# Tail of the mixing phase: placement of the last sample unit's values, in-place high/low split of the mixed activations, and PSUM tags of the output projection

A Trainium2 kernel in Tile, reviewed for correctness before it was run.

## The reference

~~~python
import math
import jax, jax.numpy as jnp
from jax import lax
import numpy as np
D_MODEL = 1024
BATCH = 1
SEQ = 1024
DEPTH = 1
DEC_BATCH = 1
DEC_SEQ = 64
PAST_LEN = 1024
CHUNK = 64
Q_BLOCK = 128
HEAD_DIM = 64
DIFF_HEADS = 4
SB_HEADS = 8
DIFF_WIDTH = DIFF_HEADS * 2 * HEAD_DIM
SB_WIDTH = SB_HEADS * HEAD_DIM
MIX_WIDTH = DIFF_WIDTH + SB_WIDTH
IN_WIDTH = 3 * MIX_WIDTH
D_FF = 4 * D_MODEL
EPS = 1e-6
NEG = -1e30
kernel_name = 'hymba_diff_stickbreaking_streaming_step'
def rmsnorm(x, g):
    xf = x.astype(jnp.float32)
    y = xf * lax.rsqrt(jnp.mean(xf * xf, axis=-1, keepdims=True) + EPS)
    return (y * g.astype(jnp.float32)).astype(x.dtype)
def alibi_slopes():
    return jnp.asarray(2.0 ** (-8.0 * np.arange(1, DIFF_HEADS + 1) / DIFF_HEADS), dtype=jnp.float32)
def lambda_init(layer):
    return 0.8 - 0.6 * math.exp(-0.3 * layer)
def modulate(c, w_ada, b_ada):
    m = jax.nn.silu(c) @ w_ada + b_ada
    return jnp.split(m[:, None, :], 6, axis=-1)
def split_proj(u):
    b, t, _ = u.shape
    cuts = [DIFF_WIDTH, 2 * DIFF_WIDTH, 3 * DIFF_WIDTH, 3 * DIFF_WIDTH + SB_WIDTH, 3 * DIFF_WIDTH + 2 * SB_WIDTH]
    qd, kd, vd, qs, ks, vs = jnp.split(u, cuts, axis=-1)
    qd = qd.reshape(b, t, DIFF_HEADS, 2, HEAD_DIM)
    kd = kd.reshape(b, t, DIFF_HEADS, 2 * HEAD_DIM)
    vd = vd.reshape(b, t, DIFF_HEADS, 2 * HEAD_DIM)
    qs = qs.reshape(b, t, SB_HEADS, HEAD_DIM)
    ks = ks.reshape(b, t, SB_HEADS, HEAD_DIM)
    vs = vs.reshape(b, t, SB_HEADS, HEAD_DIM)
    return qd, kd, vd, qs, ks, vs
def mix_queries(qd, qs, q_pos, kd, vd, ks, vs, k_pos, lam, subln_g, lam_init):
    f32 = jnp.float32
    b, tk = kd.shape[0], kd.shape[1]
    tq = qd.shape[1]
    scale = HEAD_DIM ** -0.5
    kd2 = kd.reshape(b, tk, DIFF_HEADS, 2, HEAD_DIM)
    s = jnp.einsum('bqhmd,bkhmd->bhmqk', qd.astype(f32), kd2.astype(f32)) * scale
    dist = jnp.abs(q_pos[:, None] - k_pos[None, :]).astype(f32)
    s = s - alibi_slopes()[None, :, None, None, None] * dist
    visible = (k_pos[None, :] // CHUNK) <= (q_pos[:, None] // CHUNK)
    p = jax.nn.softmax(jnp.where(visible, s, NEG), axis=-1)
    a = p[:, :, 0] - lam * p[:, :, 1]
    od = jnp.einsum('bhqk,bkhe->bqhe', a, vd.astype(f32))
    od = rmsnorm(od, subln_g) * (1.0 - lam_init)
    z = jnp.einsum('bqhd,bkhd->bhqk', qs.astype(f32), ks.astype(f32)) * scale
    earlier = k_pos[None, :] < q_pos[:, None]
    log_keep = jnp.where(earlier, jax.nn.log_sigmoid(-z), 0.0)
    between = lax.cumsum(log_keep, axis=3, reverse=True) - log_keep
    w = jnp.where(earlier, jnp.exp(jax.nn.log_sigmoid(z) + between), 0.0)
    osb = jnp.einsum('bhqk,bkhd->bqhd', w, vs.astype(f32))
    return jnp.concatenate([od.reshape(b, tq, DIFF_WIDTH), osb.reshape(b, tq, SB_WIDTH)], axis=-1)
def prompt_mix(qd, kd, vd, qs, ks, vs, lam, subln_g, lam_init):
    b, s = qd.shape[0], qd.shape[1]
    nblk = s // Q_BLOCK
    k_pos = jnp.arange(s)
    qd_blocks = qd.reshape(b, nblk, Q_BLOCK, DIFF_HEADS, 2, HEAD_DIM).swapaxes(0, 1)
    qs_blocks = qs.reshape(b, nblk, Q_BLOCK, SB_HEADS, HEAD_DIM).swapaxes(0, 1)
    def blk(args):
        i, qd_b, qs_b = args
        q_pos = i * Q_BLOCK + jnp.arange(Q_BLOCK)
        return mix_queries(qd_b, qs_b, q_pos, kd, vd, ks, vs, k_pos, lam, subln_g, lam_init)
    out = lax.map(blk, (jnp.arange(nblk), qd_blocks, qs_blocks))
    return out.swapaxes(0, 1).reshape(b, s, MIX_WIDTH)
def sample_mix(qd, kd, vd, qs, ks, vs, ck_d, cv_d, ck_s, cv_s, lam, subln_g, lam_init):
    past, t = ck_d.shape[1], qd.shape[1]
    q_pos = past + jnp.arange(t)
    k_pos = jnp.arange(past + t)
    kd_all = jnp.concatenate([ck_d.astype(kd.dtype), kd], axis=1)
    vd_all = jnp.concatenate([cv_d.astype(vd.dtype), vd], axis=1)
    ks_all = jnp.concatenate([ck_s.astype(ks.dtype), ks], axis=1)
    vs_all = jnp.concatenate([cv_s.astype(vs.dtype), vs], axis=1)
    return mix_queries(qd, qs, q_pos, kd_all, vd_all, ks_all, vs_all, k_pos, lam, subln_g, lam_init)
def pre(x, g, shift, scale):
    return rmsnorm(x, g) * (1.0 + scale) + shift
def post_add(x, y, g, gate):
    return x + gate * rmsnorm(y, g)
def ffn(h, w_up, w_down):
    return jnp.square(jax.nn.relu(h @ w_up)) @ w_down
def setup_inputs(seed: int = 0) -> dict:
    key = jax.random.key(seed)
    ks = jax.random.split(key, 24)
    f32 = jnp.float32
    nrm = lambda k, shape, s: jax.random.normal(k, shape, f32) * s
    gain = lambda k, shape: 1.0 + 0.1 * jax.random.normal(k, shape, f32)
    return {
        'x_prompt': nrm(ks[0], (BATCH, SEQ, D_MODEL), 1.0),
        'x_sample': nrm(ks[1], (DEC_BATCH, DEC_SEQ, D_MODEL), 1.0),
        'c_prompt': nrm(ks[2], (BATCH, D_MODEL), 1.0),
        'c_sample': nrm(ks[3], (DEC_BATCH, D_MODEL), 1.0),
        'cache_diff_k': nrm(ks[4], (DEPTH, DEC_BATCH, PAST_LEN, DIFF_HEADS, 2 * HEAD_DIM), 1.0),
        'cache_diff_v': nrm(ks[5], (DEPTH, DEC_BATCH, PAST_LEN, DIFF_HEADS, 2 * HEAD_DIM), 1.0),
        'cache_sb_k': nrm(ks[6], (DEPTH, DEC_BATCH, PAST_LEN, SB_HEADS, HEAD_DIM), 1.0),
        'cache_sb_v': nrm(ks[7], (DEPTH, DEC_BATCH, PAST_LEN, SB_HEADS, HEAD_DIM), 1.0),
        'w_ada': nrm(ks[8], (DEPTH, D_MODEL, 6 * D_MODEL), 0.2 * D_MODEL ** -0.5),
        'b_ada': nrm(ks[9], (DEPTH, 6 * D_MODEL), 0.02),
        'g_pre_mix': gain(ks[10], (DEPTH, D_MODEL)),
        'g_post_mix': gain(ks[11], (DEPTH, D_MODEL)),
        'w_in': nrm(ks[12], (DEPTH, D_MODEL, IN_WIDTH), D_MODEL ** -0.5),
        'lambda_q1': nrm(ks[13], (DEPTH, HEAD_DIM), 0.1),
        'lambda_k1': nrm(ks[14], (DEPTH, HEAD_DIM), 0.1),
        'lambda_q2': nrm(ks[15], (DEPTH, HEAD_DIM), 0.1),
        'lambda_k2': nrm(ks[16], (DEPTH, HEAD_DIM), 0.1),
        'diff_subln_g': gain(ks[17], (DEPTH, 2 * HEAD_DIM)),
        'w_out': nrm(ks[18], (DEPTH, MIX_WIDTH, D_MODEL), MIX_WIDTH ** -0.5),
        'g_pre_ffn': gain(ks[19], (DEPTH, D_MODEL)),
        'g_post_ffn': gain(ks[20], (DEPTH, D_MODEL)),
        'w_up': nrm(ks[21], (DEPTH, D_MODEL, D_FF), D_MODEL ** -0.5),
        'w_down': nrm(ks[22], (DEPTH, D_FF, D_MODEL), D_FF ** -0.5),
    }
def reference(x_prompt, x_sample, c_prompt, c_sample, cache_diff_k, cache_diff_v, cache_sb_k, cache_sb_v,
              w_ada, b_ada, g_pre_mix, g_post_mix, w_in, lambda_q1, lambda_k1, lambda_q2, lambda_k2,
              diff_subln_g, w_out, g_pre_ffn, g_post_ffn, w_up, w_down):
    hp, hs = x_prompt, x_sample
    dkp, dvp, skp, svp, dks, dvs, sks, svs = [], [], [], [], [], [], [], []
    for l in range(DEPTH):
        lam_init = lambda_init(l)
        f32 = jnp.float32
        lam = (jnp.exp(jnp.sum(lambda_q1[l].astype(f32) * lambda_k1[l].astype(f32)))
               - jnp.exp(jnp.sum(lambda_q2[l].astype(f32) * lambda_k2[l].astype(f32))) + lam_init)
        sh1p, sc1p, ga1p, sh2p, sc2p, ga2p = modulate(c_prompt, w_ada[l], b_ada[l])
        sh1s, sc1s, ga1s, sh2s, sc2s, ga2s = modulate(c_sample, w_ada[l], b_ada[l])
        qd, kd, vd, qs, ks_, vs = split_proj(pre(hp, g_pre_mix[l], sh1p, sc1p) @ w_in[l])
        mix_p = prompt_mix(qd, kd, vd, qs, ks_, vs, lam, diff_subln_g[l], lam_init).astype(hp.dtype)
        hp = post_add(hp, mix_p @ w_out[l], g_post_mix[l], ga1p)
        hp = post_add(hp, ffn(pre(hp, g_pre_ffn[l], sh2p, sc2p), w_up[l], w_down[l]), g_post_ffn[l], ga2p)
        dkp.append(kd); dvp.append(vd); skp.append(ks_); svp.append(vs)
        qd, kd, vd, qs, ks_, vs = split_proj(pre(hs, g_pre_mix[l], sh1s, sc1s) @ w_in[l])
        mix_s = sample_mix(qd, kd, vd, qs, ks_, vs, cache_diff_k[l], cache_diff_v[l], cache_sb_k[l], cache_sb_v[l],
                           lam, diff_subln_g[l], lam_init).astype(hs.dtype)
        hs = post_add(hs, mix_s @ w_out[l], g_post_mix[l], ga1s)
        hs = post_add(hs, ffn(pre(hs, g_pre_ffn[l], sh2s, sc2s), w_up[l], w_down[l]), g_post_ffn[l], ga2s)
        dks.append(kd); dvs.append(vd); sks.append(ks_); svs.append(vs)
    diff_k_prompt = jnp.stack(dkp)
    diff_v_prompt = jnp.stack(dvp)
    sb_k_prompt = jnp.stack(skp)
    sb_v_prompt = jnp.stack(svp)
    diff_k_sample = jnp.stack(dks)
    diff_v_sample = jnp.stack(dvs)
    sb_k_sample = jnp.stack(sks)
    sb_v_sample = jnp.stack(svs)
    return (hp, hs, diff_k_prompt, diff_v_prompt, sb_k_prompt, sb_v_prompt,
            diff_k_sample, diff_v_sample, sb_k_sample, sb_v_sample)
_drawn_inputs = setup_inputs
def setup_inputs(seed=0):
    import zlib
    import numpy as np
    out = dict(_drawn_inputs(seed))
    spreads = {}
    factors = {'cache_sb_k': 8.0,
     'cache_sb_v': 5.734,
     'g_post_mix': 4.371,
     'lambda_q1': 8.0,
     'lambda_k1': 8.0,
     'lambda_q2': 8.0,
     'lambda_k2': 8.0,
     'diff_subln_g': 5.767,
     'g_pre_ffn': 3.845,
     'g_post_ffn': 4.733}
    for name, (base, spread) in spreads.items():
        noise = np.random.default_rng([zlib.crc32(name.encode()), seed]).standard_normal(out[name].shape)
        drawn = base * np.exp(spread * noise) if base else spread * noise
        out[name] = __import__('jax').numpy.asarray(drawn.astype(out[name].dtype))
    for name, factor in factors.items():
        out[name] = (out[name] * factor).astype(out[name].dtype)
    return out
~~~

## The kernel before

This version passed the check below.

Parts that the change does not touch are left out, as marked.

~~~python
from contextlib import ExitStack
from itertools import chain
import numpy as np
import concourse.bass as bass
import concourse.tile as tile
from concourse import mybir
from concourse.masks import make_identity
F32 = mybir.dt.float32
F32R = mybir.dt.float32r
BF16 = mybir.dt.bfloat16
AF = mybir.ActivationFunctionType
ALU = mybir.AluOpType
P = 128
D = 1024
KT = D // P
TP = 1024
TS = 64
PAST = 1024
DFF = 4096
EPS = 1e-6
LAM_INIT = 0.2
BIG = 1e30
GRP = ((0, 384), (384, 384), (768, 320))
NTT = 9
def fr(ap):
    return ap.bitcast(F32)
def build(tc, I, O):
    nc = tc.nc
    ctx = ExitStack()
    sb = ctx.enter_context(tc.tile_pool(name="sb", bufs=1))
    pp = ctx.enter_context(tc.tile_pool(name="pp", bufs=2, space=bass.MemoryType.PSUM))
    dr = ctx.enter_context(tc.tile_pool(name="dr", bufs=1, space=bass.MemoryType.DRAM))
    at = tc.tile_pool(name="at", bufs=1)
    atp = at.__enter__()
    BUFS = dict(h=5, hs=1, w=6, raw=3, qk=10, v=2, s=11)
    def big(name, tag, shape, dt=F32R):
        return sb.tile(shape, dt, tag=tag, name=name, bufs=BUFS[tag])
    def small(shape, name, tag, dt=F32, bufs=2):
        return sb.tile(shape, dt, tag=tag, name=name, bufs=bufs)
    def brief(shape, name, tag, dt=F32, bufs=2):
        return atp.tile(shape, dt, tag=tag, name=name, bufs=bufs)
    def bank(name, tag):
        return pp.tile([P, 512], F32, tag=tag, name=name)
    load = nc.sync.dma_start
    mm = nc.tensor.matmul
    def split(src, hi, lo, eh=None, el=None):
        (eh or nc.scalar.copy)(hi, src)
        (el or nc.vector).tensor_tensor(lo, src, fr(hi), ALU.subtract)
    def halves(name, n=2):
        return [big(f"{name}_{i}", "s", [P, 512], F32) for i in range(n)]
    ident = sb.tile([P, P], F32, name="ident")
    make_identity(nc, ident)
    mhalf = sb.tile([P, 1], F32, name="mhalf")
# ... lines 54 to 105 left out
    sel = sb.tile([P, 2], F32, name="sel")
# ... lines 107 to 130 left out
    sc = sb.tile([P, KT, 32], F32, name="sc")
    nc.gpsimd.memset(sc, 0.0)
    sg = sb.tile([P, KT, 2], F32, name="sg")
    nc.scalar.activation(sg, cv, AF.Sigmoid)
    nc.vector.tensor_tensor(sc[:, :, 0:2], sg, cv, ALU.mult)
    colT = sb.tile([P, 24], F32, name="colT")
    colE = brief([P, 24], "colE", "ms", bufs=1)
    gsub = sb.tile([P, 1], F32, name="gsub")
# ... lines 139 to 144 left out
    gD = dr.tile([2, 2, D], F32, name="gD")
# ... lines 146 to 164 left out
    def modulation(first, cols, name):
        A, B = (sb.tile([P, KT, 2], F32, name=x + name) for x in "AB")
        def gen():
            for q in range(4):
                ks = slice(2 * q, 2 * q + 2)
                for part in range(2):
# ... lines 171 to 173 left out
                    R = big("R" + nm, "s", [P, 512], F32)[:, :256]
# ... lines 175 to 183 left out
    def gate_rows(first, gpost, name, slot, tags):
        for q in range(4):
            cols = slice(256 * q, 256 * q + 256)
            ps = yield from ada_rows(first + 256 * q, f"{name}{q}")
            R, G = (sb.tile([P, 512], F32, tag=t, name=f"{x}{name}{q}", bufs=BUFS.get(t, 2)) for x, t in zip("RG", tags))
# ... lines 189 to 199 left out
    def gate(name, slot, tag):
        GG = big("G" + name, tag, [P, 2, 1024], F32)
# ... lines 202 to 229 left out
    def weights(src, shape, name, tags=("w", "w"), el=None):
# ... lines 231 to 233 left out
        split(raw, hi, lo, el=el or nc.gpsimd)
        return hi, lo
    def dense_T(ps, w, act, g, ks=range(KT)):
        n = GRP[g][1]
# ... lines 238 to 248 left out
    PW = {}
    hT = group_tiles("h1")
    A1, B1 = (sb.tile([P, KT, 2], F32, name=n) for n in ("A1", "B1"))
    def columns(ps, q):
        R = big(f"Rm{q}", "s", [P, 512], F32)
# ... lines 254 to 260 left out
    def block_T(g, k, tag):
        ps = bank(f"px{g}{k}", tag)
        for m in range(3 * g, 3 * g + 3):
            rows, off = x_rows(m)[1], (m % 3) * P
            nc.tensor.transpose(ps[:, off : off + rows], xn[m][k // 4][:rows, (k % 4) * P : (k % 4 + 1) * P], ident[:rows, :rows])
        return ps
    def block_mod(ps, g, k, el=None, on_act=False):
        n = GRP[g][1]
        xt = small([P, 512], f"xt{g}{k}", "al")
        for j, c in ((0, slice(0, min(n, TP - GRP[g][0]))), (1, slice(256, 320)))[: 1 + (g == 2)]:
            a, b = A1[:, k, j : j + 1], B1[:, k, j : j + 1]
            if on_act and j == 0:
                nc.scalar.activation(xt[:, c], ps[:, c], AF.Identity, bias=b, scale=a)
            else:
                nc.vector.tensor_scalar(xt[:, c], ps[:, c], a, b, ALU.mult, ALU.add)
        hi, lo = (t[:, k, :n] for t in hT[g])
        split(xt[:, :n], hi, lo, el=el)
        if g == 2:
            nc.vector.tensor_tensor(hT[g][0][:, k, 320:384], xt[:, 256:320], fr(hi[:, 256:320]), ALU.subtract)
    for m in range(3):
        norm_inplace(xn[m], m)
    PS = [bank(f"p0{i}", tag) for i, tag in enumerate(("tr", "qk", "pv"))]
# ... lines 283 to 286 left out
    few_columns()
    w0 = [big(f"w{i}0r", "raw", [P, KT, P], F32) for i in range(3)]
    for i in range(3):
        PW[0, i] = big(f"w{i}0h", "w", [P, KT, P]), big(f"w{i}0l", "w", [P, KT, P])
    def first_weights(half, up=False):
        ks = slice(4 * half, 4 * half + 4)
        for i in range(3):
            c = unit_cols(0)[i]
            if up:
                load(w0[i][:, ks], w_in[:, ks, c : c + P])
                continue
            split(w0[i][:, ks], *(t[:, ks] for t in PW[0, i]), el=nc.vector)
    for q in range(4):
        for part, half in ((0, 0), (0, 1), (1, 0), (1, 1)):
# ... lines 301 to 305 left out
    for q in range(4):
        if q < 2:
            first_weights(q)
        for k in (2 * q, 2 * q + 1):
            px[k] = block_T(0, k, ("tr", "qk", "pv")[k % 3])
        ps = bank(f"pam{q}", "pj")
        for part in range(2):
            drain(ada_rows(D * part + 256 * q, f"m{q}{part}", ps[:, 256 * part : 256 * part + 256], pend))
        def work(ps=ps, q=q):
            columns(ps, q)
            for k in (2 * q, 2 * q + 1):
                block_mod(px[k], 0, k, None, k % 2 == 1)
        pend.append(work)
        if q == 3:
            pend.pop()()
# ... lines 321 to 326 left out
    lam4 = small([P, 4, 64], "lam4", "ah")
    for i, n in enumerate(("lambda_q1", "lambda_k1", "lambda_q2", "lambda_k2")):
        load(lam4[:, i, :], I[n][0].partition_broadcast(P))
    nlam = sb.tile([P, 1], F32, name="nlam")
    lsum = sb.tile([P, 2], F32, name="lsum")
# ... lines 332 to 334 left out
    nc.scalar.activation(lsum, lsum, AF.Exp)
    nc.vector.tensor_tensor(nlam, lsum[:, 1:2], lsum[:, 0:1], ALU.subtract)
    nc.vector.tensor_scalar(nlam, nlam, -LAM_INIT, None, ALU.add)
    sgn = sb.tile([P, 1], F32, name="sgn")
    nc.vector.memset(sgn, 1.0)
    nc.vector.tensor_copy(sgn[64:128], nlam[64:128])
    mixD = dr.tile([KT, P, TP + TS], F32, name="mixD")
    xD = dr.tile([NTT, P, D], F32, name="xD")
    smD = dr.tile([8, P, 2, TS], F32, name="smD")
    smV = dr.tile([8, TS, P], F32, name="smV")
    bd = atp.tile([P, 2, P], F32R, name="bd")
    for i in range(2):
        nc.scalar.copy(bd[:, i, :], zero)
    QZ = [sb.tile([P, 2 * P], F32R, name=f"qz{m}") for m in range(2)]
# ... lines 349 to 351 left out
    def pad_queries(u, m, t):
        r = slice(64 * m, 64 * m + 64)
        nc.gpsimd.tensor_copy(QZ[m][r], fr(U[u]["Q"][m][r, P * t : P * t + 2 * P]))
    def family(u):
        return (0, u * P) if u < 4 else (1, (u - 4) * P)
# ... lines 357 to 360 left out
    def natural(f, u, g, out, name):
        fam, uc = family(u)
        c0, n = GRP[g]
        nt = 3 if g < 2 else 2
        pt = bank("pn" + name, "pv")
        for i in range(nt):
            nc.tensor.transpose(pt[:, i * P : (i + 1) * P], f[:, i * P : (i + 1) * P], ident)
# ... lines 368 to 377 left out
    U = [dict() for _ in range(8)]
    vlast = sb.tile([P, 1], F32, name="vlast")
    def proj_q(u, g, wq):
        c0, n = GRP[g]
        qs = -0.125 if u < 4 else 0.125
        if g == 0:
            U[u]["Q"] = [big(f"Q{u}{m}", "qk", [P, TP]) for m in range(2)]
        Q = U[u]["Q"]
        if u + g:
            ps = bank(f"pq{u}{g}", "pj")
            yield from dense_T(ps, wq, hT, g)
        else:
            ps = PS[0]
        w = min(n, TP - c0)
        for m in range(2):
            r, o = slice(64 * m, 64 * m + 64), slice(64 - 64 * m, 128 - 64 * m)
            nc.scalar.mul(Q[m][r, c0 : c0 + w], ps[r, :w], qs)
            nc.vector.scalar_tensor_tensor(Q[m][o, c0 : c0 + w], ps[r, :w], qs, fr(Q[m][r, c0 : c0 + w]), ALU.mult, ALU.subtract)
        if g == 2:
            qsm = brief([P, TS], f"qsm{u}", "ms", bufs=1)
            nc.scalar.mul(qsm, ps[:, 256:320], qs)
            load(smD[u, :, 0, :], qsm)
    def proj_k(u, g, wk):
        c0, n = GRP[g]
        if g == 0:
            U[u]["Kd"] = [big(f"K{u}{m}", "qk", [P, TP]) for m in range(2)]
            U[u]["Kl"] = big(f"Kl{u}", "qk", [P, TP])
        Kd, Kl = U[u]["Kd"], U[u]["Kl"]
        if u + g:
            ps = bank(f"pk{u}{g}", "pj")
            yield from dense_T(ps, wk, hT, g)
        else:
            ps = PS[1]
        w = min(n, TP - c0)
        cols = slice(c0, c0 + w)
        kf = small([P, 384], f"kf{u}{g}", "kf", bufs=2)
        nc.scalar.copy(kf[:, :n], ps[:, :n])
        for m in range(2):
            r, o = slice(64 * m, 64 * m + 64), slice(64 - 64 * m, 128 - 64 * m)
            nc.scalar.copy(Kd[m][r, cols], ps[r, :w])
            nc.scalar.copy(Kd[m][o, cols], ps[r, :w])
            nc.vector.tensor_tensor(Kl[r, cols], ps[r, :w], fr(Kd[m][r, cols]), ALU.subtract)
        if g == 2:
            load(smD[u, :, 1, :], kf[:, 256:320])
        natural(kf, u, g, kout, f"k{u}{g}")
        yield 0.33
    def proj_v(u, g, wv):
        c0, n = GRP[g]
        if g == 0:
            U[u]["V"] = big(f"V{u}", "v", [P, 8, 2, P])
        V = U[u]["V"]
        if u + g:
            ps = bank(f"pv{u}{g}", "pj")
            yield from dense_T(ps, wv, hT, g)
        else:
# ... lines 433 to 436 left out
        if u >= 4:
            df = small([P, 384], f"df{u}{g}", "kf", bufs=2)
            if g == 0:
                nc.gpsimd.tensor_copy(df[:, 0:1], vf[:, 0:1])
            else:
                nc.gpsimd.tensor_tensor(df[:, 0:1], vf[:, 0:1], vlast, ALU.subtract)
            nc.gpsimd.tensor_tensor(df[:, 1:w], vf[:, 1:w], vf[:, 0 : w - 1], ALU.subtract)
            if g < 2:
                nc.gpsimd.tensor_copy(vlast, vf[:, w - 1 : w])
        ptv, o = natural(vf, u, g, vout, f"v{u}{g}")
        if g == 2:
            load(smV[u], o[:TS, 2])
        ms = slice(3 * g, min(3 * g + 3, 8))
        if u >= 4:
            yield 0.33
            pt = bank(f"pdv{u}{g}", "pj")
            for i in range(ms.stop - ms.start):
                nc.tensor.transpose(pt[:, i * P : (i + 1) * P], df[:, i * P : (i + 1) * P], ident)
# ... lines 455 to 458 left out
        else:
            q4 = V.rearrange("p m a (b d) -> p m (a b) d", b=2)
            h_, l_ = q4[:, ms, 0::3, :], q4[:, ms, 1:3, :]
            src = src.rearrange("p t (a d) -> p t a d", a=2)
        split(src, h_, l_)
        yield 0.33
    def proj(u, g):
        for i, f in enumerate((proj_q, proj_k, proj_v)):
            if (u, i) not in PW:
                PW[u, i] = proj_weights(u, i)
            for n, c in enumerate(f(u, g, PW[u, i])):
                yield c
                if u == 0 and g == 1:
                    n += (0, 8, 17)[i]
                    if n >= 5 and (n - 5) % 2 == 0 and (n - 5) // 2 < KT:
                        k = (n - 5) // 2
                        block_mod(block_T(2, k, "tr"), 2, k, nc.gpsimd, k % 2 == 1)
                        yield 0.4
            if g == 2 and u < 7:
                PW[u + 1, i] = proj_weights(u + 1, i)
    def ready_1():
        for m in range(3, 6):
            norm_inplace(xn[m], m)
        for k in range(KT):
            block_mod(block_T(1, k, "tr"), 1, k, nc.gpsimd, k % 2 == 1)
    def qk(u, m, t, c0, w, name):
        S = U[u]
        ps = bank(name, "qk")
        qt = slice(P * t, P * t + P)
        mm(ps[:, :w], lhsT=S["Q"][m][:, qt], rhs=S["Kd"][m][:, c0 : c0 + w], start=True, stop=False)
        mm(ps[:, :w], lhsT=QZ[m][:, (t % 2) * P : (t % 2 + 1) * P], rhs=S["Kl"][:, c0 : c0 + w], start=False, stop=True)
# ... lines 490 to 492 left out
    def transposed(srcs, name, kr=P):
        pt = bank("pt" + name, "tr")
        for i, a in enumerate(srcs):
            nc.tensor.transpose(pt[:kr, i * P : (i + 1) * P], a, ident)
        n = len(srcs) * P
        ah, al = (small([P, 512], f"{x}{name}", x, F32R, bufs=2) for x in ("ah", "al"))
        split(pt[:kr, :n], ah[:kr, :n], al[:kr, :n])
        return ah, al
    def apply_rows(po, parts, values):
# ... lines 502 to 511 left out
        for blocks, kr, name, pre in parts:
            if pre:
                pre()
            pend.append((*transposed(blocks, name, kr), blocks, kr))
            yield 0.11 * len(blocks)
            if len(pend) == 2:
# ... lines 518 to 524 left out
    def exp_rows(e, mn, l):
        for i, a in enumerate(e):
            nc.scalar.activation(a, a, AF.Exp, bias=mn, scale=-1.0, accum_out=l[:, i : i + 1])
        for i in range(1, len(e)):
            nc.vector.tensor_tensor(l[:, 0:1], l[:, 0:1], l[:, i : i + 1], ALU.add)
    def to_mix(od, rows, mx, name):
        pt = bank(f"pm{name}", "pv")
        nc.tensor.transpose(pt[:, :rows], od[:rows], ident[:rows, :rows])
        nc.scalar.activation(mx, pt[:, :rows], AF.Copy, scale=gsub)
    mixes = {}
    class Diff:
# ... lines 536 to 542 left out
        def score(self):
            u, t = self.u, self.t
            if t == 0:
                tables[u] = big(f"T{u}", "raw", [P, 1024], F32)
                load(tables[u], I["dist"][u])
            T = tables[u]
            ch = chunks(P * (t + 1))
            self.e, self.l = [], []
            for m in range(2):
                s = halves(f"s{self.name}{m}", len(ch))
                e = [a[:, :w] for a, (_, w) in zip(s, ch)]
                mn = brief([P, 2], f"mn{self.name}{m}", "mn", bufs=4)
                for c, (c0, w) in enumerate(ch):
                    ps = qk(u, m, t, c0, w, f"pz{self.name}{m}{c}")
                    o = 896 - P * t + c0
                    nc.vector.tensor_tensor_reduce(
# ... lines 559 to 562 left out
                exp_rows(e, mn[:, len(ch) - 1 : len(ch)], l)
                self.e.append(e)
                self.l.append(l[:, 0:1])
            cf = brief([P, 1], f"cf{self.name}", "cf", bufs=3)
            nc.vector.reciprocal(cf, self.l[1])
            nc.vector.scalar_tensor_tensor(cf, self.l[0], nlam, cf, ALU.mult, ALU.mult)
            self.cf = cf
        def apply(self):
            u, t = self.u, self.t
            V = U[u]["V"]
            self.po = po = bank(f"po{self.name}", "pv")
            parts = []
            for c, (c0, w) in enumerate(chunks(P * (t + 1))):
                e0, e1 = self.e[0][c], self.e[1][c]
                def pre(e0=e0, e1=e1):
                    nc.vector.scalar_tensor_tensor(e0, e1, self.cf, e0, ALU.mult, ALU.add)
                parts.append(([e0[:, i : i + P] for i in range(0, w, P)], P, f"{self.name}{c}", pre))
            yield from apply_rows(po, parts, lambda j: V[:, j])
            le = brief([P, 1], f"le{self.name}", "le", bufs=1)
            nc.gpsimd.tensor_scalar(le, self.l[0], self.l[0], EPS, ALU.mult, ALU.mult)
            od = brief([P, P], f"od{self.name}", "od", bufs=1)
            o1 = brief([P, P], f"o1{self.name}", "o1", bufs=1)
            nc.scalar.copy(o1, po[:, P:256])
            nc.vector.tensor_tensor(od, po[:, 0:P], o1, ALU.add)
            r = rstd(sumsq([od], P, f"ssd{self.name}", [o1]), P, f"rsd{self.name}", add=le, inv=1.0 / P)
            nc.gpsimd.tensor_scalar(od, od, r, None, ALU.mult)
            self.od = od
        def finish(self):
# ... lines 591 to 595 left out
            if t % 2 == 1:
                load(mixD[u, :, (t - 1) * P : (t + 1) * P], mx)
    def stick(s, kp):
        n = len(s)
        for c in reversed(range(n)):
# ... lines 601 to 604 left out
            if c < n - 1:
                nc.gpsimd.tensor_tensor(s[c][:, w - 1 : w], s[c][:, w - 1 : w], kp[c + 1][:, 0:1], ALU.mult)
    def taken(s, kp):
        n = len(s)
# ... lines 609 to 611 left out
    def earlier(s, kp, n):
        for a, f in ((s, 0.0), (kp, 1.0)):
            nc.gpsimd.affine_select(a, a, pattern=[[-1, n]], compare_op=ALU.is_gt, fill=f, base=0, channel_multiplier=1)
    class Stick:
        def __init__(self, u, q, hd):
# ... lines 617 to 620 left out
        def score(self):
            u, q, hd = self.u, self.q, self.hd
            self.w = []
            for t in (2 * q, 2 * q + 1):
                ch = chunks(P * (t + 1))
                s, kp = ([a[:, :w] for a, (_, w) in zip(halves(f"{x}{self.name}{t}", len(ch)), ch)] for x in "sk")
                for c, (c0, w) in enumerate(ch):
                    ps = qk(u, hd, t, c0, w, f"pz{self.name}{t}{c}")
                    nc.scalar.activation(s[c], ps, AF.Sigmoid)
                    nc.scalar.activation(kp[c], ps, AF.Sigmoid, scale=-1.0)
                    yield 0.43 * w / 512
                d = s[-1][:, -P:]
                nc.gpsimd.affine_select(d, d, pattern=[[-1, P]], compare_op=ALU.is_gt, fill=0.0, base=0, channel_multiplier=1)
                taken(s, kp)
                self.w.append(s)
        def apply(self):
            u, q, hd = self.u, self.q, self.hd
            r, o = slice(64 * hd, 64 * hd + 64), slice(64 - 64 * hd, 128 - 64 * hd)
            V = U[u]["V"]
            po = bank(f"po{self.name}", "pv")
            pend = []
            def times(jp, ah, al):
                for i in range(2):
# ... lines 644 to 646 left out
                    out = po[:, P:256] if lone else po[:, 0:256]
                    cc = slice(256, 384) if lone else slice(256 * i, 256 * i + 256)
                    mm(out, lhsT=v, rhs=ah[:, cc], start=(j == 0), stop=False, skip_group_check=True)
                    mm(out, lhsT=v, rhs=al[:, cc], start=False, stop=lone, skip_group_check=True)
            for jp in range(q + 1):
                blocks = [(j, t) for j in (2 * jp, 2 * jp + 1) for t in range(2) if not (j == 2 * q + 1 and t == 0)]
                src = [self.w[t][j // 4][:, (j % 4) * P : (j % 4 + 1) * P] for j, t in blocks]
                pend.append((jp, *transposed(src, f"{self.name}{jp}")))
                yield 0.11 * len(src)
                if len(pend) == 2:
# ... lines 657 to 662 left out
            if hd == 0:
                mixes[u] = brief([P, 256], f"mx{self.name}", "mx", bufs=1)
            mx = mixes[u]
            ot = brief([P, 256], f"ot{self.name}", "so2", bufs=1)
            nc.scalar.copy(ot[r], po[o, 0:256])
            nc.vector.tensor_tensor(mx[r], po[r, 0:256], ot[r], ALU.add)
            if hd == 1:
                load(mixD[u, :, 256 * q : 256 * q + 256], mx)
        def finish(self):
            pass
    ck = [I[n].rearrange("l b (t p) h d -> p (l b t) (h d)", p=P) for n in ("cache_diff_k", "cache_sb_k")]
    cvv = [I[n].rearrange("l b (t p) h d -> p (l b t) (h d)", p=P) for n in ("cache_diff_v", "cache_sb_v")]
    SCH = ((0, 512), (512, 512), (1024, 64))
    class Sample:
        def __init__(self, u):
            self.u, self.name, self.cost = u, f"S{u}", 6.3
        def ready(self):
            pass
        def cache(self):
            u = self.u
            fam, uc = family(u)
            kr = big(f"ckr{u}", "raw", [P, 8, P], F32)
            load(kr, ck[fam][:, :, uc : uc + P])
            vr = big(f"cvr{u}", "raw", [P, 8, P], F32)
            load(vr, cvv[fam][:, :, uc : uc + P])
            kn = small([P, 2, TS], f"kn{u}", "kf")
            load(kn, smD[u])
            vn = small([TS, P], f"vn{u}", "kf")
            load(vn, smV[u])
            kh, kl = (big(f"ck{x}{u}", "qk", [P, PAST]) for x in "hl")
            for half in range(2):
                ps = bank(f"pck{u}{half}", "qk")
                for i in range(4):
                    nc.tensor.transpose(ps[:, i * P : (i + 1) * P], kr[:, 4 * half + i, :], ident)
                cols = slice(512 * half, 512 * half + 512)
                split(ps, kh[:, cols], kl[:, cols])
                yield 0.43
            Kn = brief([P, 2, TS], f"Kn{u}", "Kn", F32R, bufs=1)
            split(kn[:, 1, :], Kn[:, 0, :], Kn[:, 1, :])
            for m in range(2):
                r = slice(64 * m, 64 * m + 64)
                split(kn[r, 0, :], bd[r, 0, r], bd[r, 1, r])
            self.keys = [(kh[:, 0:512], kl[:, 0:512]), (kh[:, 512:], kl[:, 512:]), (Kn[:, 0, :], Kn[:, 1, :])]
            Vn = brief([TS, 2, P], f"Vn{u}", "Vn", F32R, bufs=1)
            split(vn, Vn[:, 0, :], Vn[:, 1, :])
            V = []
            for i in range(2):
                v = big(f"cv{u}{i}", "qk", [P, 4, 2, P])
                split(vr[:, 4 * i : 4 * i + 4], v[:, :, 0, :], v[:, :, 1, :], el=nc.gpsimd)
                V.append(v)
            self.V = lambda j: V[j // 4][:, j % 4] if j < 8 else Vn
        def products(self, c):
            w = SCH[c][1]
            ps = bank(f"pz{self.name}{c}", "qk")
            h_, l_ = self.keys[c]
            mm(ps[:, :w], lhsT=bd[:, 0, :], rhs=h_, start=True, stop=False)
            mm(ps[:, :w], lhsT=bd[:, 0, :], rhs=l_, start=False, stop=False)
            mm(ps[:, :w], lhsT=bd[:, 1, :], rhs=h_, start=False, stop=True)
            return ps[:, :w]
        def row(self, n):
            return halves(f"{n}{self.u}") + [brief([P, TS], f"{n}t{self.u}", "stl", bufs=2)]
        def score(self):
            u = self.u
            yield from self.cache()
            if u < 4:
                T = self.row("Ts")
                for a, (c0, w) in zip(T, SCH):
                    load(a, I["dist_s"][u, :, c0 : c0 + w])
                s = self.row("ss")
                mn = brief([P, 3], f"smn{u}", "smn")
                for c in range(3):
                    nc.vector.tensor_tensor_reduce(
                        s[c], self.products(c), T[c], op0=ALU.add, op1=ALU.min,
                        scale=1.0, scalar=(3e38 if c == 0 else mn[:, c - 1 : c]), accum_out=mn[:, c : c + 1])
                    yield 0.65
                l = brief([P, 3], f"sl{u}", "sl", bufs=2)
                exp_rows(s, mn[:, 2:3], l)
                nc.vector.reciprocal(l[:, 0:1], l[:, 0:1])
                nc.vector.tensor_tensor(l[:, 0:1], l[:, 0:1], sgn, ALU.mult)
                self.l = l[:, 0:1]
            else:
                s, kp = self.row("ss"), self.row("sk")
                for c in range(3):
                    ps = self.products(c)
                    nc.scalar.activation(s[c], ps, AF.Sigmoid)
                    nc.scalar.activation(kp[c], ps, AF.Sigmoid, scale=-1.0)
                    yield 0.65
                for hd in range(2):
                    r = slice(64 * hd, 64 * hd + 64)
                    earlier(s[2][r], kp[2][r], TS)
                stick(s, kp)
            self.s = s
        def apply(self):
            u, s = self.u, self.s
            po = bank(f"po{self.name}", "pv")
            parts = [([s[c][:, i * P : (i + 1) * P] for i in range(4)], P, f"{self.name}{c}", None) for c in range(2)]
            yield from apply_rows(po, parts + [([s[2]], TS, f"{self.name}2", None)], self.V)
            o2 = brief([P, 256], f"so2{u}", "so2", bufs=1)
            od = brief([P, P], f"sod{u}", "od", bufs=1)
            if u < 4:
# ... lines 763 to 767 left out
                r = rstd(sumsq([od[:TS]], TS, f"sss{u}", [o3]), TS, f"srs{u}", inv=1.0 / P)
                nc.gpsimd.tensor_scalar(od[:TS], od[:TS], r[:TS], None, ALU.mult)
            else:
                nc.scalar.copy(o2, po[:, 0:256])
                for hd in range(2):
                    r = slice(64 * hd, 64 * hd + 64)
                    nc.vector.tensor_tensor(od[r, 0:64], o2[r, 64 * hd : 64 * hd + 64], o2[r, 128 + 64 * hd : 192 + 64 * hd], ALU.add)
            self.od = od
        def finish(self):
# ... lines 777 to 780 left out
            else:
                pt = bank(f"pm{self.name}", "tr")
                nc.tensor.transpose(pt[:64, :P], self.od[:, 0:64], ident)
                nc.scalar.copy(ms[0:64], pt[0:64, 0:64])
                nc.scalar.copy(ms[64:128], pt[0:64, 64:128])
            load(mixD[u, :, TP:], ms)
    class Filler:
        def __init__(self):
            self.todo, self.debt = [], 0.0
        def add(self, gen, cost, name=None):
            self.todo.append([gen, cost, name])
        def left(self):
            return sum(x[1] for x in self.todo)
# ... lines 794 to 825 left out
    for u in range(4):
        sections.append([Diff(u, t) for t in range(8)])
    for u in range(4, 8):
        sections.append([Stick(u, q, hd) for q in range(4) for hd in range(2)])
    for u in range(7):
        if u != 3:
            sections[u + 1].insert((1,1,2,2,1,1,2)[u], Sample(u))
    sections[3].append(Sample(3))
    sections[7].insert(8, Sample(7))
    steps = [st for sec in sections for st in sec]
    need = []
    for u in range(8):
        sec = [st for st in sections[u] if not isinstance(st, Sample)]
        for st, g in zip((sec[0], sec[2], sec[6]), range(3)):
            need.append((steps.index(st), (u, g)))
    cost = [st.cost for st in steps]
    drain(proj(0, 0))
    ready_1()
    for m in range(6, 9):
        norm_inplace(xn[m], m)
    rows = chain(gate_rows(2 * D, I["g_post_mix"], "r1", 0, ("s", "s")), mod2)
    rows2 = gate_rows(5 * D, I["g_post_ffn"], "r2", 1, ("s", "s"))
    def some(rows, n):
        for c in rows:
            if c is None:
                n -= 1
                if n == 0:
                    return
            else:
                yield c
    for u in range(8):
        for g in range(3):
            if u + g:
                fill.add(proj(u, g), 12, (u, g))
            if u > 1 and g < 2:
                fill.add(some(rows, 1), 1)
    steps[0].ready()
    drain(steps[0].score())
    prev = None
    for j, st in enumerate(steps):
        nxt = steps[j + 1] if j + 1 < len(steps) else None
        for i, mark in need:
            if i == j + 1:
                fill.until(mark)
        ratio = max([fill.cost_to(mark) / sum(cost[j : i - 1]) for i, mark in need if i > j + 1 and sum(cost[j : i - 1]) > 0] + [0.0])
        if nxt is not None:
            nxt.ready()
        for c in merge(st.apply(), nxt.score() if nxt is not None else ()):
            fill.spend(c * ratio)
        if prev is not None:
            prev.finish()
        prev = st
    for x in fill.todo:
        drain(x[0])
    prev.finish()
    wo = []
    w_out = I["w_out"][0].rearrange("(k p) n -> p k n", p=P)
    for k in range(KT):
        wo.append(weights(w_out[:, k, :], [P, 1024], f"wo{k}", ("w", "w") if k < 3 else ("qk", "qk"), el=nc.gpsimd))
    mT = group_tiles("m")
    for g, (c0, n) in enumerate(GRP):
        hi, lo = mT[g]
        for k in range(KT):
            st = big(f"mst{g}{k}", "s", [P, 512], F32)
            load(st[:, :n], mixD[k, :, c0 : c0 + n])
            split(st[:, :n], hi[:, k, :n], lo[:, k, :n])
            if g == 2:
                nc.vector.tensor_tensor(hi[:, k, 320:384], st[:, 256:320], fr(hi[:, k, 256:320]), ALU.subtract)
    GG1 = gate("g1", 0, "v")
    h2 = [None] * 3
    pend = []
    def tail_T(m, xn):
        g = m // 3
        if h2[g] is None:
            h2[g] = pair("h2", g)
        modulated_T(xn, m, A2, B2, h2, f"b{m}")
    for m in range(NTT):
        g, off = m // 3, (m % 3) * P
        hi, lo = mT[g]
        src, rows = x_rows(m)
        x = halves(f"xr{m}")
        load_halves(x, src, rows)
        pss = []
        for i in range(2):
            ps = bank(f"py{m}{i}", "qk" if i else "pv")
            cols = slice(512 * i, 512 * i + 512)
            for k in range(KT):
                wh, wl = wo[k]
                mm(ps, lhsT=hi[:, k, off : off + P], rhs=wh[:, cols], start=(k == 0), stop=False)
                mm(ps, lhsT=hi[:, k, off : off + P], rhs=wl[:, cols], start=False, stop=(m == 8 and k == 7))
                if m < 8:
                    mm(ps, lhsT=lo[:, k, off : off + P], rhs=wh[:, cols], start=False, stop=(k == 7))
            pss.append(ps)
        if pend:
            tail_T(*pend.pop())
        if m == 8:
            ysm = halves("ysm")
            for i in range(2):
                nc.scalar.copy(ysm[i][:TS], pss[i][64:128, :])
                nc.vector.tensor_tensor(ysm[i][:TS], ysm[i][:TS], pss[i][:TS, :], ALU.add)
            pss = ysm
        xn = halves(f"xn{m}")
        jk = [small([P, 512], f"jk{m}{i}", "ah") for i in range(2)]
        for i in range(2):
            nc.vector.tensor_tensor(xn[i][:rows], pss[i][:rows], GG1[:rows, int(m == 8), 512 * i : 512 * i + 512], ALU.mult)
        r = rstd(sumsq([p[:rows] for p in pss], rows, f"sso{m}", jk), rows, f"rso{m}")
        for i in range(2):
            nc.vector.scalar_tensor_tensor(x[i][:rows], xn[i][:rows], r[:rows], x[i][:rows], ALU.mult, ALU.add)
            load(xD[m, :rows, 512 * i : 512 * i + 512], x[i][:rows])
        r = rstd(sumsq([a[:rows] for a in x], rows, f"ssb{m}", jk), rows, f"rsb{m}")
        for i in range(2):
            nc.scalar.activation(xn[i][:rows], x[i][:rows], AF.Copy, scale=r[:rows])
        pend.append((m, xn))
    w_up = I["w_up"][0].rearrange("(k p) n -> p k n", p=P)
    w_dn = I["w_down"][0].rearrange("(j p) n -> p j n", p=P)
    at.__exit__(None, None, None)
    ffp = ctx.enter_context(tc.tile_pool(name="ff", bufs=1))
    acc = [big(f"acc{m}", "qk", [P, 1024], F32) for m in range(NTT)]
    NB = DFF // 256
    def up_tiles(b):
        hid = []
        for g in range(3):
            if g == 2:
                a = big(f"r{b}{g}", "v", [P, 2, 2, 384])
                rh, rl = [a[:, 0, 0], a[:, 0, 1]], [a[:, 1, 0], a[:, 1, 1]]
            else:
                rh = [big(f"rh{b}{g}{i}", "s", [P, 384]) for i in range(2)]
                if g == 0:
                    rl = [big(f"rl{b}{g}{i}", "s", [P, 384]) for i in range(2)]
                else:
                    rl = [small([P, 384], f"rl{b}{g}{i}", ("ah", "al")[i], F32R) for i in range(2)]
            hid.append((rh, rl))
        return hid
    def split_weights(src, shape, name, pool, tag, bufs, el):
        raw = big(name + "r", "raw", shape, F32)
        hi, lo = (pool.tile(shape, F32R, tag=tag, name=name + x, bufs=bufs) for x in "hl")
        load(raw, src)
        split(raw, hi, lo, el=el)
        return hi, lo
    def up_weights(b, i):
        pool, tag, bufs = (sb, "w", BUFS["w"]) if i else (ffp, "w2", 2)
        return split_weights(w_up[:, :, (2 * b + i) * P : (2 * b + i + 1) * P], [P, KT, P], f"wu{b}{i}", pool, tag, bufs, nc.vector)
    def down_weights(b, i, spare=False):
        pool, tag, bufs = (ffp, "w2", 2) if spare else (sb, "w", BUFS["w"])
        return split_weights(w_dn[:, 2 * b + i, :], [P, 1024], f"wd{b}{i}", pool, tag, bufs, nc.vector if i else nc.gpsimd)
    def up(b, i, g, wu, hid):
        n = GRP[g][1]
        rh, rl = hid[g]
        ps = bank(f"pu{b}{g}{i}", "pj")
        drain(dense_T(ps, wu, h2, g))
        sq = small([P, 384], f"sq{b}{g}{i}", "kf")
        nc.scalar.activation(sq[:, :n], ps[:, :n], AF.Relu)
        nc.vector.tensor_tensor(sq[:, :n], sq[:, :n], sq[:, :n], ALU.mult)
        split(sq[:, :n], rh[i][:, :n], rl[i][:, :n])
        if g == 2:
            nc.vector.tensor_tensor(rh[i][:, 320:384], sq[:, 256:320], fr(rh[i][:, 256:320]), ALU.subtract)
    def down(b, m, blocks, then=None):
        g, off = m // 3, (m % 3) * P
        terms = [(hid[g][0][j], hid[g][1][j], wd[j]) for hid, wd in blocks for j in range(2)]
        for i in range(2):
            cols = slice(512 * i, 512 * i + 512)
            ps = bank(f"pd{b}{m}{i}", ("pv", "tr", "qk")[(2 * m + i) % 3])
            for j, (rh, rl, (wh, wl)) in enumerate(terms):
                end = j == len(terms) - 1
                mm(ps, lhsT=rh[:, off : off + P], rhs=wh[:, cols], start=(j == 0), stop=False)
# ... lines 991 to 1001 left out
    def last_down(b, m, blocks, G):
        rows = P if m < 8 else TS
        ss = small([P, 2], f"ssf{m}", "ss", bufs=4)
        xy = big(f"xy{m}", "h", [P, 2, 1024], F32)
        x, y = xy[:, 0], xy[:, 1]
        load(x[:rows], xD[m, :rows, :])
        def half(i, ps):
# ... lines 1009 to 1012 left out
            nc.scalar.activation(ps[:rows], a[:rows], AF.Square, accum_out=ss[:rows, i : i + 1])
            cols = slice(512 * i, 512 * i + 512)
            nc.vector.tensor_tensor(y[:rows, cols], a[:rows], G[:rows, cols], ALU.mult)
        down(b, m, blocks, half)
        def finish():
            nc.gpsimd.tensor_tensor(ss[:rows, 0:1], ss[:rows, 0:1], ss[:rows, 1:2], ALU.add)
            r = rstd(ss[:rows, 0:1], rows, f"rsf{m}")
            out = y_p[m * P : (m + 1) * P, :] if m < 8 else y_s
            for i in range(2):
                cols = slice(512 * i, 512 * i + 512)
                nc.vector.scalar_tensor_tensor(y[:rows, cols], y[:rows, cols], r[:rows], x[:rows, cols], ALU.mult, ALU.add)
                load(out[:, cols], y[:rows, cols])
# ... lines 1025 to 1032 left out
    for b in range(NB - 1):
# ... lines 1034 to 1045 left out
        if last:
# ... lines 1047 to 1049 left out
            for m in (8, *range(8)):
                done.append(last_down(b, m, [(hid, wd), (nh, wd2)], GG2[:, int(m == 8)]))
                if len(done) == 2:
                    done.pop(0)()
# ... lines 1054 to 1056 left out
_INS = [
# ... lines 1058 to 1061 left out
_OUTS = [
# ... lines 1063 to 1081 left out
def kernel(**inputs):
# ... lines 1083 to 1088 left out
    for name, a in given.items():
        arrays[f"in_{name}"] = a
        I[name] = nc.dram_tensor(f"in_{name}", a.shape, mybir.dt.from_np(a.dtype), kind="ExternalInput").ap()
    for name, shape in _OUTS:
        O[name] = nc.dram_tensor(f"out_{name}", shape, F32, kind="ExternalOutput").ap()
# ... lines 1094 to 1098 left out
~~~

## The change

The change lets the output projection start sooner once attention ends. The last sample unit keeps its split cache values in the `v` ring, in the slot unit 6 has vacated, so two more `qk` slots are free for prefetching `w_out`. The mixed activations are loaded straight into the low-half tiles and split in place in three larger pieces, without the `mst` staging tiles. Even row tiles of the projection accumulate in the `pj` banks, idle by then, and odd ones stay in `pv` and `qk`.

~~~diff
--- before.py
+++ after.py
@@ -704,13 +704,15 @@
                 split(kn[r, 0, :], bd[r, 0, r], bd[r, 1, r])
             self.keys = [(kh[:, 0:512], kl[:, 0:512]), (kh[:, 512:], kl[:, 512:]), (Kn[:, 0, :], Kn[:, 1, :])]
             Vn = brief([TS, 2, P], f"Vn{u}", "Vn", F32R, bufs=1)
             split(vn, Vn[:, 0, :], Vn[:, 1, :])
-            V = []
-            for i in range(2):
-                v = big(f"cv{u}{i}", "qk", [P, 4, 2, P])
+            if u < 7:
+                V = [big(f"cv{u}{i}", "qk", [P, 4, 2, P]) for i in range(2)]
+            else:
+                V = big(f"cv{u}", "v", [P, 8, 2, P])
+                V = [V[:, 4 * i : 4 * i + 4] for i in range(2)]
+            for i, v in enumerate(V):
                 split(vr[:, 4 * i : 4 * i + 4], v[:, :, 0, :], v[:, :, 1, :], el=nc.gpsimd)
-                V.append(v)
             self.V = lambda j: V[j // 4][:, j % 4] if j < 8 else Vn
         def products(self, c):
             w = SCH[c][1]
             ps = bank(f"pz{self.name}{c}", "qk")
@@ -885,13 +887,13 @@
     mT = group_tiles("m")
     for g, (c0, n) in enumerate(GRP):
         hi, lo = mT[g]
         for k in range(KT):
-            st = big(f"mst{g}{k}", "s", [P, 512], F32)
-            load(st[:, :n], mixD[k, :, c0 : c0 + n])
-            split(st[:, :n], hi[:, k, :n], lo[:, k, :n])
+            load(fr(lo[:, k, :n]), mixD[k, :, c0 : c0 + n])
+        for k in (slice(0, 4), slice(4, 7), slice(7, 8)):
+            split(fr(lo[:, k, :n]), hi[:, k, :n], lo[:, k, :n])
             if g == 2:
-                nc.vector.tensor_tensor(hi[:, k, 320:384], st[:, 256:320], fr(hi[:, k, 256:320]), ALU.subtract)
+                nc.gpsimd.tensor_copy(hi[:, k, 320:384], fr(lo[:, k, 256:320]))
     GG1 = gate("g1", 0, "v")
     h2 = [None] * 3
     pend = []
     def tail_T(m, xn):
@@ -906,9 +908,9 @@
         x = halves(f"xr{m}")
         load_halves(x, src, rows)
         pss = []
         for i in range(2):
-            ps = bank(f"py{m}{i}", "qk" if i else "pv")
+            ps = bank(f"py{m}{i}", ("pv", "qk")[i] if m % 2 else "pj")
             cols = slice(512 * i, 512 * i + 512)
             for k in range(KT):
                 wh, wl = wo[k]
                 mm(ps, lhsT=hi[:, k, off : off + P], rhs=wh[:, cols], start=(k == 0), stop=False)
~~~

## The check

The check is the build for the chip, then a run in the instruction-level simulator with its race detector on. The run must end, and the outputs must be finite and agree with the reference within bounds. The ways it can end:

A. it passes
B. a data race: two accesses to the same memory (SBUF, PSUM or DRAM) that nothing orders, a PSUM bank conflict among them
C. a semaphore race: a wait that different increments can meet, or an increment or clear that is not ordered with a wait and can change what the wait sees
D. deadlock or hang: instructions wait on each other for ever, whether the build finds the cycle, the simulator stops, or the run times out
E. NaN or inf turns up in an output or on the way
F. wrong values: finite, but they differ from the reference by more than the check allows
G. a read of memory that was never written or still holds another tile's data, or an access out of bounds
H. the build refuses the kernel: no space, an operand or instruction that the hardware rules do not allow, or a check of the builder such as low-precision accumulation
I. the chip stops the program with an error

## The review, before the run

**Slots of tag `v` (2 buffers).**
- `cv7` is [P, 8, 2, P], 2048 words per partition, the same as `V{u}` and `GG1`, so the ring does not grow.
- `Sample(6)` goes into `sections[7]` first, so `insert(8, Sample(7))` lands just before the last `Stick(7, 3, 1)`. At that point V7 is live. V6 had its last read in section 6, so `cv7` takes V6's slot.
- `GG1` follows and needs `cv7` or V7 to be released. Neither release depends on the projection, so there is no cycle.
- The comprehension `[V[:, 4 * i : 4 * i + 4] for i in range(2)]` reads the tile before the name is rebound. The lambda later sees the list. `V[j // 4][:, j % 4]` has the same [P, 2, P] shape as before.

**Slots of tag `qk` (10 buffers).** In late section 7 the live tiles are five for unit 7 and two for `kh`, `kl`. The ten `wo` tiles for k = 3..7 follow in code order. Two fewer claimants can only loosen this ring.

**In-place split of `mT`.**
- The eight DMAs write `fr(lo[:, k, :n])`, F32 to F32 with no cast, so they are legal on the sync queue. The Trainium skill's page on DMA says a float32r destination would count as a cast, and the bitcast avoids that.
- ScalarE then copies `fr(lo)` to `hi`. VectorE writes `lo = fr(lo) - fr(hi)` over the identical access pattern. It reads `hi`, so it runs after the ScalarE read of `lo`, and Tile tracks both edges.
- The slices 0:4, 4:7 and 7:8 cover all eight k, and every column `:n` has been loaded before it is read.
- For group 2, `hi[:, k, 320:384]` is copied from `lo` columns 256:320 after the subtraction. That is the same rounded difference the old code computed. Row tile 8 reads `hi` columns 256:384, all written.
- `lo` already took 320 columns in group 2 in the old code, so no bound moves.

**Slots of tags `h`, `hs`, `s`.** First writes become lo before hi, but all of them still follow the last `proj(7, g)`, which releases `h1`. `h2[0]` still waits for row tile 2's matmuls, as before. The 24 `mst` tiles leave the `s` ring and nothing joins it.

**DRAM.** The `mixD` ranges read are unchanged, and Tile orders them after the stores.

**PSUM.**
- Four tags with two banks each fill the eight banks. Row tile m = 0 takes both `pj` banks, m = 1 takes one `pv` and one `qk`, and m = 2 takes `pj` again after m = 0's product and sum of squares have read it.
- The danger is a cycle. `tail_T(0)` cannot write `h2[0]` until row tile 2's matmuls release `mT[0]`. If its transposes held both `pj` banks, row tile 2 could not start.
- `modulated_T` is not shown. The `block_T` transposes of groups 1 and 2 use `tr`, and the two halves of four blocks in `modulated_T` would fit the two `tr` banks. Even if it held only one `pj` bank, row tile 2 could run its two halves in turn through the other.
- Accumulation flags are untouched: each bank's group has one `start` and one `stop`.

**Operand rules.** `lo` is now a float32r matmul operand whose first writer is a plain F32 DMA. If a builder check on rounding looked at every writer of the tile instead of the last one, it might object. The last writer of every byte the matmuls read rounds to float32r. The GpSimd copy into float32r has a precedent in `pad_queries`, and no GpSimd operand is in PSUM.

**Numerics.** `hi` and `lo` hold the same values as before and the matmul order is the same.

**Least trusted.** The unseen bank tag in `modulated_T` against `("pv", "qk")[i] if m % 2 else "pj"`, then the F32 DMA into a float32r tile.

A 0.80, B 0.02, C 0.01, D 0.06, E 0.01, F 0.02, G 0.01, H 0.06, I 0.01

Forecast: A.

## The result

The version passed the check. It also gave the right result on a Trainium2 chip.

## An earlier try

An earlier version of this change produced NaN or inf:

~~~text
NonfiniteError: smV_489 has 8192 nan elements, 100%
~~~

From that version to this one:

~~~diff
--- before.py
+++ after.py
@@ -827,19 +827,19 @@
     sections = []
     for u in range(4):
         sections.append([Diff(u, t) for t in range(8)])
     for u in range(4, 8):
         sections.append([Stick(u, q, hd) for q in range(4) for hd in range(2)])
     for u in range(7):
         if u != 3:
             sections[u + 1].insert((1,1,2,2,1,1,2)[u], Sample(u))
     sections[3].append(Sample(3))
-    sections[7].insert(7, Sample(7))
+    sections[7].insert(8, Sample(7))
     steps = [st for sec in sections for st in sec]
     need = []
     for u in range(8):
         sec = [st for st in sections[u] if not isinstance(st, Sample)]
         for st, g in zip((sec[0], sec[2], sec[6]), range(3)):
             need.append((steps.index(st), (u, g)))
     cost = [st.cost for st in steps]
     drain(proj(0, 0))
     ready_1()
~~~

## Which parts matter

Each of these was run through the same check:

- the change without its part at lines 708 to 712 (from `V = []`) of the kernel before: passed the check
- the change without its part at lines 889 to 893 (from `st = big(f"mst{g}{k}", "s", [P, 512], F32)`) of the kernel before: passed the check
- the change without its part at lines 910 to 910 (from `ps = bank(f"py{m}{i}", "qk" if i else "pv")`) of the kernel before: passed the check

## Why

The version passed the check and gave the right result on a chip. The change without any one of its three parts also passed, so no part is needed to repair another. Combinations with two parts removed were not run.

**Where `Sample(7)` sits.** This is the narrowest place, and the earlier try decides it. `load(vn, smV[u])` must be traced after `load(smV[u], o[:TS, 2])` in `proj_v` for g = 2. Tile orders accesses by the order in which they are traced, so a read traced first gets no edge from the later store.

Inside the step loop as printed, the only forced completion is `fill.until(mark)`; what is left in `fill.todo` is drained after the loop. The marks skip samples: `if not isinstance(st, Sample)`. The mark (7, 2) hangs on `sec[6]`, which is `Stick(7, 3, 0)`.

`Sample(6)` enters section 7 at position 2.
- With `insert(8, Sample(7))`, `Stick(7, 3, 0)` stands at position 7 and `Sample(7)` at position 8. The mark is forced in the trip of position 6, and the sample's `score()` is traced in the trip of position 7.
- With `insert(7, Sample(7))`, the sample stands at position 7 and the stick at position 8. The sample's `score()` is traced in the trip of position 6, and the mark is forced only in the next trip.

The tool reported `smV_489 has 8192 nan elements, 100%`. One unit's slice is 64 × 128 = 8192 elements, so a whole slice was NaN when it was read, as a slice not yet stored would be. The Filler's body is left out, so how far its pacing had got is inferred.

**Tag `v`.** `cv7` fits the old size: 8·2·128 = 2048 words, the same as `V7` and `GG1`. `V7` is still read by the last stick. `cv7` takes the other of the two slots, whose previous holder `V6` has its last read at the end of section 6.

**In-place split.** `split` writes `hi` from `src` first and then `lo` from `src` minus `fr(hi)`. Here `src` is `lo` itself. The subtraction reads `hi`, so it follows the ScalarE read of `lo`. It reads and writes exactly the same elements, so no element is overwritten before its own read. Subtracting into `lo` before the copy to `hi` would read `hi` before it was written (not run).

**Row tile 8.** Its offset is (8 % 3) · 128 = 256, so it reads `hi` columns 256:384. In the printed code columns 320:384 come only from `nc.gpsimd.tensor_copy(hi[:, k, 320:384], fr(lo[:, k, 256:320]))`. Without that line they would be unwritten. Placed before the split, it would copy the full value in place of the residual. Neither was run.

**PSUM.** Trip m = 0 takes both `pj` banks, m = 1 takes one `pv` and one `qk`, and m = 2 takes `pj` again. `pend` is empty at m = 0, so `tail_T` for tile 0 is called at m = 1, before the matmuls of m = 2 in code order.

If its transposes held both `pj` banks until its output was written and that output waited for the `h` slots that the matmuls of m = 2 release, the m = 2 matmuls would wait for the tail and the tail for them. The pass rules that cycle out. Which tag `modulated_T` uses is not settled.

**Dtype.** The builder accepted a plain F32 DMA into a float32r tile that VectorE later rewrites. Why it accepted that DMA is not settled. Speed is not shown either.

## On a chip

The chip run gave the right result. How this version behaves over repeated runs or on other inputs is not covered by anything shown. The smV slip surfaced because the simulator fills unwritten memory with NaN; what a chip would have read there is not shown.

## The review in hindsight

The forecast was right. The steps that carried it were counted against the code: the `v` ring with `cv7` in the slot of `V6`, the ordering edge through `hi` in the in-place split, the columns 256:384 of row tile 8, and the `pj` cycle that needs both banks held.

One thing went unsaid, on a line the change does not touch. The review worked out that `insert(8, Sample(7))` lands just before `Stick(7, 3, 1)`, but used that only for the `v` slots. Its DRAM line says "The `mixD` ranges read are unchanged" and leaves out `smD` and `smV`. `Sample(7)` reads its new keys and values from those two tensors, and their last writes come in `proj(7, 2)`. The earlier try failed there, one position away. Setting `need` beside the position of `Sample(7)` would have shown that the mark falls one trip before the sample's `score()`. The change leaves that line as it was, so the omission did not affect the forecast.

The probability given to a builder refusal over the F32 DMA was a fair doubt, and the passing run closed it.

## What to carry to other kernels

Where a scheduler loop traces producers through a paced filler and forces them only at marks, check every consumer against the marks, including those the mark list skips. Moving a step by one position can put a DRAM read before its store in traced order; Tile then adds no edge that makes the read wait, and where the memory was never written and is read as a float the simulator reports NaN. When a split is done in place, confirm that the element ranges coincide, that the high half is written first, and that any copy of the low half comes after the subtraction.
